# A change to a kernel

A Trainium2 kernel in Tile for eight cores. Each change is traced through the code before it is run; then its result is given, and at the end why.

## The inputs

From the reference program:

~~~python
D_MODEL = 1024
BATCH = 1
SEQ = 512
DEPTH = 2
POOL_WINDOWS = (2, 4, 8, 16)
N_POOL_GROUPS = len(POOL_WINDOWS)
POOL_WIDTH = D_MODEL
POOL_GROUP = POOL_WIDTH // N_POOL_GROUPS
SSD_EXPAND = 2
SSD_INNER = SSD_EXPAND * D_MODEL
SSD_HEAD_DIM = 64
SSD_HEADS = SSD_INNER // SSD_HEAD_DIM
SSD_GROUPS = 4
SSD_HEADS_PER_GROUP = SSD_HEADS // SSD_GROUPS
SSD_STATE = 128
SSD_CONV = 5
SSD_CHUNK = 128
SSD_CONV_CH = SSD_INNER + 2 * SSD_GROUPS * SSD_STATE
N_BRANCHES = 2
D_FF = 2816
FFN_CONV = 3
ALPHA = (2 * DEPTH) ** 0.25
BETA = (8 * DEPTH) ** -0.25
LN_EPS = 1e-5
RMS_EPS = 1e-5
IN_SPLITS = (POOL_WIDTH, POOL_WIDTH + SSD_INNER, POOL_WIDTH + SSD_INNER + SSD_CONV_CH,
             POOL_WIDTH + SSD_INNER + SSD_CONV_CH + 2 * SSD_HEADS)
IN_COLS = IN_SPLITS[-1] + N_BRANCHES * D_MODEL
kernel_name = 'hybrid_pool_ssd_convffn_encoder'
_drawn_inputs = setup_float32
def setup_float32(seed: int = 0) -> dict:
    key = jax.random.key(0)
    ks = jax.random.split(key, 21)
    nrm = lambda k, shp, sc: jax.random.normal(k, shp, jnp.float32) * sc
    L = DEPTH
    dt0 = jnp.exp(jax.random.uniform(ks[8], (L, 2, SSD_HEADS), jnp.float32,
                                     np.log(1e-3), np.log(1e-1)))
    return {
        'x': nrm(ks[0], (BATCH, SEQ, D_MODEL), 1.0),
        'w_in': nrm(ks[1], (L, D_MODEL, IN_COLS), D_MODEL ** -0.5),
        'pool_w': nrm(ks[2], (L, N_POOL_GROUPS, POOL_GROUP, POOL_GROUP), POOL_GROUP ** -0.5),
        'pool_scale': 1.0 + nrm(ks[3], (L, POOL_WIDTH), 0.02),
        'ssd_conv_w': nrm(ks[4], (L, SSD_CONV, SSD_CONV_CH), SSD_CONV ** -0.5),
        'ssd_conv_b': nrm(ks[5], (L, SSD_CONV_CH), 0.02),
        'a_log': jnp.log(jax.random.uniform(ks[6], (L, 2, SSD_HEADS), jnp.float32, 1.0, 16.0)),
        'dt_bias': dt0 + jnp.log(-jnp.expm1(-dt0)),
        'd_skip': 1.0 + nrm(ks[7], (L, SSD_HEADS), 0.02),
        'ssd_norm_g': 1.0 + nrm(ks[9], (L, SSD_INNER), 0.02),
        'w_ssd_proj': nrm(ks[10], (L, SSD_INNER, D_MODEL), SSD_INNER ** -0.5),
        'w_out': nrm(ks[11], (L, D_MODEL, D_MODEL), BETA * D_MODEL ** -0.5),
        'ln1_g': 1.0 + nrm(ks[12], (L, D_MODEL), 0.02),
        'ln1_b': nrm(ks[13], (L, D_MODEL), 0.02),
        'w_up': nrm(ks[14], (L, D_MODEL, 2 * D_FF), D_MODEL ** -0.5),
        'ffn_conv_w': nrm(ks[15], (L, FFN_CONV, 2 * D_FF), FFN_CONV ** -0.5),
        'ffn_conv_b': nrm(ks[16], (L, 2 * D_FF), 0.02),
        'w_down': nrm(ks[17], (L, D_FF, D_MODEL), BETA * D_FF ** -0.5),
        'ln2_g': 1.0 + nrm(ks[18], (L, D_MODEL), 0.02),
        'ln2_b': nrm(ks[19], (L, D_MODEL), 0.02),
    }
def setup_float32(seed=0):
    import zlib
    import numpy as np
    out = dict(_drawn_inputs(seed))
    spreads = {}
    factors = {'pool_scale': 8.0,
     'ssd_conv_b': 6.519,
     'd_skip': 8.0,
     'ssd_norm_g': 8.0,
     'ffn_conv_b': 6.077}
    for name, (base, spread) in spreads.items():
        noise = np.random.default_rng([zlib.crc32(name.encode()), seed]).standard_normal(out[name].shape)
        drawn = base * np.exp(spread * noise) if base else spread * noise
        out[name] = __import__('jax').numpy.asarray(drawn.astype(out[name].dtype))
    for name, factor in factors.items():
        out[name] = (out[name] * factor).astype(out[name].dtype)
    return out
def setup_inputs():
    return {k: jnp.asarray(v).astype(jnp.bfloat16) for k, v in setup_float32(0).items()}
~~~

## The kernel

This version passes the check below. Parts that the changes do not touch are left out, as marked.

~~~python
import numpy as np
import ml_dtypes
import concourse.bass as bass
from contextlib import ExitStack
from concourse import mybir
BF = mybir.dt.bfloat16
F32 = mybir.dt.float32
AF = mybir.ActivationFunctionType
OP = mybir.AluOpType
GROUPS = [list(range(8))]
L = 2
D = 1024
# ... lines 13 to 44 left out
def _consts():
    k = np.arange(128)
    ident = np.eye(128)
# ... lines 48 to 55 left out
A_PS = 18
NA = 19
# ... lines 58 to 61 left out
NB = 72
def kernel(tc, ins, outs):
# ... lines 64 to 66 left out
    ctab = nc.inline_tensor(_consts(), name="const_tab")
    V, S, G, T, SP = nc.vector, nc.scalar, nc.gpsimd, nc.tensor, nc.sync
    with ExitStack() as es:
        cp = es.enter_context(tc.sbuf_pool(name="const", bufs=1))
        wp = es.enter_context(tc.sbuf_pool(name="wts", bufs=1))
        ap = es.enter_context(tc.sbuf_pool(name="acts", bufs=1))
        tp = es.enter_context(tc.sbuf_pool(name="tmp", bufs=2))
        pmm = es.enter_context(tc.psum_pool(name="pmm", bufs=2))
        pw = es.enter_context(tc.psum_pool(name="pw", bufs=2))
        py = es.enter_context(tc.psum_pool(name="py", bufs=1))
        psm = es.enter_context(tc.psum_pool(name="psm", bufs=1))
        pf = es.enter_context(tc.psum_pool(name="pf", bufs=1))
        def mmp(shape, dt=F32, name="mmp"):
            return pmm.tile(shape, dt, name=name, tag="mm")
        def wps(shape, dt=F32, name="wps"):
            return pw.tile(shape, dt, name=name, tag="w")
        def sps(shape, dt=F32, name="sps"):
            return psm.tile(shape, dt, name=name, tag="s")
        def fps_(shape, dt=F32, name="fil"):
            return pf.tile(shape, dt, name=name, tag="f")
        def yps(t, shape, name):
            return py.tile(shape, F32, name=name, tag=f"y{t}")
        x_tok = ap.tile([128, 4, D], BF, name="x_tok", tag="bl")
# ... lines 90 to 96 stand in the diff
        tri = (tf, tb)
        strict = (sf, sb)
# ... lines 99 to 104 stand in the diff
        dtb = cp.tile([128, L, 8], BF, name="dtb")
        alg = cp.tile([128, L, 8], BF, name="alg")
        dsr = cp.tile([128, L * 4], BF, name="dsr")
        dcol = cp.tile([128, L, 2], F32, name="dcol")
        cw, cb_ = ins["ssd_conv_w"], ins["ssd_conv_b"]
        c0 = pid * 256
        cB = 2048 + pid * 128
        def load_early_rows():
            G.dma_start(out=rowsA[A_CWB : A_CWB + 5, :, :], in_=cw[:, :, bass.ds(cB, 128)].rearrange("l k c -> k l c"))
            G.dma_start(out=rowsA[A_CBB : A_CBB + 1, :, :], in_=cb_[:, bass.ds(cB, 128)].unsqueeze(0))
            for t in range(2):
                G.dma_start(
                    out=rowsA[A_CW + 5 * t : A_CW + 5 * t + 5, :, :],
                    in_=cw[:, :, bass.ds(c0 + 128 * t, 128)].rearrange("l k c -> k l c"),
                )
# ... lines 120 to 133 stand in the diff
            for r, n in ((B_L1G, "ln1_g"), (B_L1B, "ln1_b"), (B_L2G, "ln2_g"), (B_L2B, "ln2_b")):
                SP.dma_start(out=rowsB[r : r + 8, :, :], in_=ins[n][:, :].rearrange("l (k c) -> k l c", c=128))
            for gv in range(2):
                fo_ = pid * 352 + 2816 * gv
                fw, fb = ins["ffn_conv_w"], ins["ffn_conv_b"]
                for j in range(2):
                    r = B_FW + 6 * gv + 3 * j
                    SP.dma_start(
                        out=rowsB[r : r + 3, :, :], in_=fw[:, :, bass.ds(fo_ + 128 * j, 128)].rearrange("l k c -> k l c")
                    )
                r = B_FW2 + 3 * gv
                SP.dma_start(out=rowsB[r : r + 3, :, 0:96], in_=fw[:, :, bass.ds(fo_ + 256, 96)].rearrange("l k c -> k l c"))
                r = B_FB + 2 * gv
                SP.dma_start(out=rowsB[r : r + 2, :, :], in_=fb[:, bass.ds(fo_, 256)].rearrange("l (k c) -> k l c", c=128))
                r = B_FB2 + gv
                SP.dma_start(out=rowsB[r : r + 1, :, 0:96], in_=fb[:, bass.ds(fo_ + 256, 96)].unsqueeze(0))
# ... lines 150 to 153 left out
        colsA = cp.tile([128, L, NA], F32, name="colsA")
        colsB = cp.tile([128, L, NB], F32, name="colsB")
        nega = cp.tile([128, L, 8], F32, name="nega")
        w_in = ins["w_in"]
        def alloc_in(l):
            return dict(
                dt=wp.tile([128, 8, 64], BF, name=f"wdt{l}", tag="wdt"),
                B=wp.tile([128, 8, 128], BF, name=f"wB{l}", tag="wB"),
                xs=wp.tile([128, 8, 256], BF, name=f"wxs{l}", tag="wxs"),
                z=wp.tile([128, 8, 256], BF, name=f"wz{l}", tag="wz"),
                p=wp.tile([128, 8, 128], BF, name=f"wpl{l}", tag="wpl"),
                g0=wp.tile([128, 8, 128], BF, name=f"wg0{l}", tag="wg0"),
                g1=wp.tile([128, 8, 128], BF, name=f"wg1{l}", tag="wg1"),
                pm=wp.tile([128, 2, 128], BF, name=f"wpm{l}", tag="wpm"),
            )
# ... lines 169 to 177 stand in the diff
                ld("g0", 6208 + pid * 128, 128),
                ld("p", pid * 128, 128),
                SP.dma_start(out=w["pm"][:], in_=ins["pool_w"][l, 0, :, :].rearrange("(k p) c -> p k c", p=128)),
            ]
        def load_ssd(l):
            ws = wp.tile([128, 16, D], BF, name=f"wssd{l}", tag="wssd")
            r = []
            for q in range(8):
                r.append(
                    SP.dma_start(
                        out=ws[:, 2 * q : 2 * q + 2, :],
                        in_=ins["w_ssd_proj"][l, 256 * q : 256 * q + 256, :].rearrange("(k p) c -> p k c", p=128),
# ... lines 190 to 192 left out
        def load_out(l):
            wo = wp.tile([128, 8, D], BF, name=f"wout{l}", tag="wout")
            r = []
            for q in range(4):
                r.append(
# ... lines 198 to 203 left out
        def load_ffn(l):
            wu = wp.tile([128, 2, 8, 352], BF, name=f"wup{l}", tag="wup")
            wd = wp.tile([128, 3, D], BF, name=f"wdn{l}", tag="wdn")
            r = []
            for gv in range(2):
                r.append(
                    SP.dma_start(
                        out=wu[:, gv, :, :],
                        in_=ins["w_up"][l, :, bass.ds(pid * 352 + 2816 * gv, 352)].rearrange("(k p) c -> p k c", p=128),
                    )
                )
            r.append(SP.dma_start(out=wd[:, 0:2, :], in_=ins["w_down"][l, 0:256, :].rearrange("(k p) c -> p k c", p=128)))
            r.append(SP.dma_start(out=wd[0:96, 2, :], in_=ins["w_down"][l, 256:352, :]))
            return wu, wd, r
        def gate(loads, inst):
            for ld in loads:
                tc.add_manual_dep(
                    ld.ins,
                    inst.ins.name,
                    mybir.DependencyInfo(mybir.DependencyClass.Sync, mybir.DependencyReason.DATA),
                    reason="meter",
                )
        win = alloc_in(0)
        load_early_rows()
        load_in(0, win)
        SP.dma_start(out=ptb[:], in_=ptab[bass.ds(pid, 1), :, :].rearrange("o p (n c) -> (o p) n c", n=4))
# ... lines 230 to 232 left out
        pend, pend2 = ls, lo_
        def new_xT(nm):
            return ap.tile([128, 8, 512], BF, name=nm, tag="xT")
        xT = new_xT("xTi")
        for i in range(4):
            for q in range(2):
                ps = mmp([128, 4, 128], BF, name="xtp")
                for d in range(4):
                    T.transpose(ps[:, d, :], x_tok[:, i, 512 * q + 128 * d : 512 * q + 128 * d + 128], ident)
# ... lines 242 to 248 stand in the diff
            o = 0
            for base, w in parts:
# ... lines 251 to 257 stand in the diff
            ps = wps([128, NA], BF, name="rowsT")
# ... lines 259 to 268 stand in the diff
            for n, r in enumerate((B_L1G, B_L1B, B_L2G, B_L2B)):
                order(G.tensor_copy(lnx[:, n, :, :], colsB[:, l, r : r + 8].unsqueeze(2).to_broadcast([128, 8, 64])), after)
            return lnx
        def expand_ng(l, after):
            ngx = ap.tile([128, 2, 8, 64], BF, name=f"ngx{l}", tag="ngx")
            for t in range(2):
                order(
                    G.tensor_copy(
                        ngx[:, t, :, :], colsB[:, l, B_NG + t : B_NG + 16 : 2].unsqueeze(2).to_broadcast([128, 8, 64])
                    ),
                    after,
                )
            return ngx
        def cA(l, r):
            return colsA[:, l, r : r + 1]
        def cB_(l, r, w=128):
            return colsB[0:w, l, r : r + 1]
        def rhs_x(d):
            return xT[:, d, :]
        def in_half(ps, w, k0, h):
            lo, hi = HALF[h]
            first = None
            for d in range(8):
                last = T.matmul(
                    ps[:, lo:hi], w[:, d, k0 : k0 + 128], xT[:, d, lo:hi], start=(h == 0 and d == 0), stop=(d == 7),
# ... lines 294 to 297 left out
        def in_tile(w, k0, nm, alloc=mmp):
            ps = alloc([128, 512], name=nm)
            first, _ = in_half(ps, w, k0, 0)
            in_half(ps, w, k0, 1)
            return ps, first
        def table(func, *after):
            inst = S.activation(junk[:], eps[:], func)
# ... lines 305 to 325 stand in the diff
            return (eng or V).scalar_tensor_tensor(dst, th[:], 1.0, xh, OP.add, OP.mult)
        def conv_pe(ps, n, pc, dst):
            cin = tp.tile([128, 512], BF, name="cin", tag="cin", bufs=3)
            ci = S.copy(cin[:], ps[:])
            T.matmul(
                pc[:], dgc[:, 6 * n + 5, :], ones1.unsqueeze(1).to_broadcast([128, 4, 128]), start=True, stop=False,
                skip_group_check=True,
            )
            for k in (2, 0, 1, 3, 4):
                sft = k - 2
                a, b = ((-sft, 512), (0, 512 + sft)) if sft < 0 else ((0, 512 - sft), (sft, 512))
                T.matmul(
                    pc[:, a[0] : a[1]], dgc[:, 6 * n + k, :], cin[:, b[0] : b[1]], start=False, stop=(k == 4),
# ... lines 339 to 342 left out
        def warm(t, n):
            wt = fps_([128, 256], name="warm")
            for _ in range(n):
                T.matmul(wt[:], ident, t[:].rearrange("p d c -> p (d c)"), start=True, stop=True)
        def layer_norm(which, n, srcs, xo, lnx, splits, sfx, nwarm, last):
            gx, bx = lnx[:, 2 * which, :, 0:n], lnx[:, 2 * which + 1, :, 0:n]
            def tl(nm):
                return tp.tile([128, 8, n], BF, name=nm, tag=nm + sfx, bufs=1)
# ... lines 351 to 353 left out
            ds = [(8 // nd * q, 8 // nd * (q + 1)) for q in range(nd)]
# ... lines 355 to 375 left out
            si = S.activation(sd[:], var[:], AF.Sqrt, bias=eps[:])
            if last is not None:
                last(si)
            rs = tp.tile([128, n], F32, name="rs", tag="rs" + sfx, bufs=1)
            V.reciprocal(rs[:], sd[:])
            xn = ap.tile([128, 8, n], BF, name="xn", tag="xn" + sfx)
            for a, b in splits:
                V.tensor_tensor(
                    cg[:, :, a:b], cg[:, :, a:b], rs[:, a:b].unsqueeze(1).to_broadcast([128, 8, b - a]), OP.mult
                )
                V.tensor_tensor(xn[:, :, a:b], cg[:, :, a:b], bx[:, :, a:b], OP.add)
            return xn
        def allgather(xT, pieces):
            with tc.collective(
                replica_groups=GROUPS, shared_outs=[xT[:, :, lo:hi] for lo, hi, _ in pieces], sems=len(pieces)
            ) as cc:
                for k, (lo, hi, src) in enumerate(pieces):
                    i = cc.remote_dma_broadcast_einops(
                        xT[:, :, lo:hi], src, remote_sem=cc.sems[k], repeat="R p d f -> S p d (R f)"
# ... lines 395 to 401 stand in the diff
            return al
        ex = ap.tile([128, 16, 4], F32, name="ex", tag="ex")
        V.memset(ex[:], 0.0)
        for l in range(L):
            xo, _ = slice_x("xo", [(0, 32), (256, 32)])
            dps = sps([128, 4, 64], name="dps")
            def dt_tile(i):
                for d in range(8):
                    m = T.matmul(
                        dps[:, i, :], xT[:, d, 128 * i : 128 * i + 128], win["dt"][:, d, :],
# ... lines 412 to 414 left out
            psB = fps_([128, 512], name="psB")
            psX = [mmp([128, 512], name=f"psX{t}") for t in range(2)]
            if l == 0:
                for i in range(4):
                    last_dps = dt_tile(i)
                first_mm, _ = in_half(psB, win["B"], 0, 0)
# ... lines 421 to 445 left out
            dtv = tp.tile([128, 4, 2, 4], F32, name="dtv", tag="dtv")
# ... lines 447 to 458 left out
            T.matmul(cum[:, 2:4, :, :].rearrange("p d i h -> p i d h"), ones1, adt[:], start=True, stop=True)
            cumS = tp.tile([128, 4, 4, 4], F32, name="cumS", tag="cumS")
# ... lines 461 to 464 left out
            V.tensor_tensor(ex[:, 2:8:5, :], ex[:, 1:7:5, :], tof[:, 1:3, :], OP.add)
            V.tensor_tensor(ex[:, 8:14:5, :], ex[:, 9:15:5, :], tob[:, 1:3, :], OP.add)
            V.tensor_tensor(ex[:, 3:4, :], ex[:, 2:3, :], tof[:, 2:3, :], OP.add)
            V.tensor_tensor(ex[:, 12:13, :], ex[:, 13:14, :], tob[:, 1:2, :], OP.add)
            fac = tp.tile([128, 16, 4], F32, name="fac", tag="fac")
            S.activation(fac[:], ex[:], AF.Exp)
            for c in range(4):
                V.tensor_tensor(
                    fac[:, 5 * c : 4 * c + 4, :], fac[:, 5 * c : 4 * c + 4, :],
                    dtv[:, c, 0:1, :].to_broadcast([128, 4 - c, 4]), OP.mult,
                )
                if c:
                    V.tensor_tensor(
# ... lines 478 to 490 stand in the diff
                    G.tensor_tensor(
                        bl[:, c, dr, :, :], strict[dr].unsqueeze(1).to_broadcast([128, 4, 128]),
                        adt[:, c, dr, :].unsqueeze(2).to_broadcast([128, 4, 128]), OP.mult,
                    )
            for c in range(2):
                for dr in range(2):
# ... lines 497 to 506 stand in the diff
            ]
            zs = ap.tile([128, 2, 512], BF, name="zs", tag="zs")
            def z_tile(t, alloc, after):
                ps, f = in_tile(win["z"], 128 * t, "psZ", alloc)
                if after is not None:
                    order(f, after)
                th = tp.tile([128, 512], F32, name="th", tag="cacc", bufs=4)
# ... lines 514 to 519 stand in the diff
                for h in range(4):
                    for dr in range(2):
                        T.matmul(
                            wp_[:, h, :], bl[:, c, dr, h, :], tri[dr], start=(h == 0 and dr == 0),
                            stop=(h == 3 and dr == 1), skip_group_check=True,
                        )
                S.activation(Wd[:, c, :, :], wp_[:], AF.Exp)
            ef = ap.tile([128, 2, 2, 512], BF, name="ef", tag="ef")
            for dr in range(2):
                c_lo, c_hi = (1, 4) if dr == 0 else (0, 3)
                for t in range(2):
                    ep = wps([128, 512], name="efp")
                    for c in range(c_lo, c_hi):
                        T.matmul(
                            ep[:, 128 * c : 128 * c + 128],
                            adx[:, c, dr, 2 * t : 2 * t + 2, :].rearrange("p h q -> p (h q)"),
                            tri[dr],
                            start=True,
# ... lines 538 to 580 stand in the diff
            H = [ap.tile([128, 2, 256], BF, name=f"H{j}", tag=f"H{j}") for j in range(4)]
            for j in (1, 2, 3, 0):
                sp_ = wps([128, 2, 256], name="stp")
                for dr in range(2):
                    srcs = range(0, j) if dr == 0 else range(j + 1, 4)
                    for n, c in enumerate(srcs):
                        T.matmul(
                            sp_[:, dr, :], tokB[:, c, :], xv[c][:, j, :, :].rearrange("p h q -> p (h q)"),
# ... lines 589 to 591 left out
                S.copy(H[j][:, lo:hi, :], sp_[:, lo:hi, :])
            sc = ap.tile([128, 2, 4, 128], BF, name="sc", tag="sc")
            for dr in range(2):
                V.tensor_tensor(sc[:, dr, :, :], scs[:], tri[dr].unsqueeze(1).to_broadcast([128, 4, 128]), OP.mult)
            MT = ap.tile([128, 2, 4, 4, 128], BF, name="MT", tag="bl")
            for c in range(4):
                for dr in range(2):
                    (G if c == 3 else V).tensor_tensor(
                        MT[:, dr, c, :, :], Wd[:, c, :, :], sc[:, dr, c, :].unsqueeze(1).to_broadcast([128, 4, 128]), OP.mult
                    )
            dg = tp.tile([128, 2, 128], BF, name="dg", tag="dg")
            for t in range(2):
                V.tensor_scalar(dg[:, t, :], ident, dcol[:, l, t : t + 1], None, OP.mult)
            yt = [yps(t, [128, 512], f"y{t}") for t in range(2)]
            yo = ap.tile([128, 2, 2, 512], BF, name="yo", tag="adx")
            vv = [ap.tile([128, 512], BF, name=f"vv{t}", tag=f"vv{t}") for t in range(2)]
            vT = [ap.tile([128, 8, 64], BF, name=f"vT{t}", tag=f"vT{t}") for t in range(2)]
# ... lines 609 to 618 stand in the diff
                T.matmul(yt[t][:], dg[:, t, :], xsT[t][:], start=True, stop=False, skip_group_check=True)
            for t in range(2):
                for c in range(4):
                    sl = slice(128 * c, 128 * c + 128)
                    for dr in range(2):
                        for hh in range(2):
                            h = 2 * t + hh
                            lhs = xv[c][:, c, h, :] if dr == 0 else xb[c][:, h, :]
                            T.matmul(
                                yt[t][64 * hh : 64 * hh + 64, sl], lhs, MT[:, dr, c, h, :],
                                start=False, stop=False, skip_group_check=True,
                            )
            uo = ap.tile([128, 512], BF, name="uo", tag="own")
# ... lines 632 to 648 stand in the diff
                    last_yi = T.matmul(yt[t][:, fs], ident, yo[:, dr, t, fs], start=False, stop=(dr == 1), skip_group_check=True)
                last_vv = V.scalar_tensor_tensor(vv[t][:], yt[t][:], 0.5, zs[:, t, :], OP.mult, OP.mult)
            with tc.collective(replica_groups=GROUPS, shared_outs=[t[:] for t in vT], sems=2) as cc:
                for t in range(2):
                    i = cc.remote_dma_broadcast_einops(
                        vT[t][:].rearrange("p r (h f) -> p r h f", h=2), vv[t][:], remote_sem=cc.sems[t],
# ... lines 655 to 661 stand in the diff
                    T.matmul(
                        qps[:, i, :], ul[:, bass.ds(grp * 2 + t, 1), 128 * i : 128 * i + 128].rearrange("p o f -> p (o f)"),
                        win["pm"][:, t, :], start=(t == 0), stop=(t == 1),
# ... lines 665 to 670 stand in the diff
                    pps[:, 128 * i : 128 * i + 128], q[:, i, :], ptb[:, i, 8:136], start=(i == 0), stop=False,
                    skip_group_check=True,
                )
            for i in range(4):
                if i > 0:
                    T.matmul(
                        pps[:, 128 * i - 8 : 128 * i], q[:, i, :], ptb[:, i, 0:8], start=False, stop=True, skip_group_check=True
                    )
                if i < 3:
                    T.matmul(
# ... lines 681 to 707 stand in the diff
            pg = [tp.tile([128, 8, 64], BF, name="pg", tag="pg", bufs=3) for _ in range(4)]
            first_so = None
            for g in range(4):
                for kk in range(4):
                    k = 4 * g + kk
                    for d in range(8):
                        m = T.matmul(
                            so[g][:, d, :], wssd[:, k, 128 * d : 128 * d + 128], vg[:, kk % 2, 2 * g + kk // 2, :],
                            start=(kk == 0 and d == 0), stop=(kk == 3), skip_group_check=True,
                        )
                        first_so = first_so or m
                if g == 0:
                    for n in range(4):
                        for t in range(2):
                            for j in range(2):
                                T.matmul(
# ... lines 724 to 733 left out
                if g == 1:
                    for n in range(4):
                        for j in range(2):
                            T.matmul(
                                rsb[:, n, :], rsh[:, j, n : n + 1].to_broadcast([64, 128]), ident[0:64, 0:64],
                                start=(n == 0 and j == 0), stop=(j == 1), skip_group_check=True,
                            )
                    rsS = tp.tile([128, 4, 64], F32, name="rsS", tag="rsS", bufs=1)
                    S.copy(rsS[:], rsb[:])
            for g in range(4):
                for q in range(1 if g < 3 else 2):
                    ds = slice(0, 8) if g < 3 else slice(4 * q, 4 * q + 4)
                    nd = ds.stop - ds.start
                    V.tensor_tensor(
                        pg[g][:, ds, :], so[g][:, ds, :], rsS[:, g, :].unsqueeze(1).to_broadcast([128, nd, 64]), OP.mult
                    )
                    if g:
# ... lines 751 to 757 stand in the diff
                for k in range(8):
                    for d in range(4):
                        T.matmul(
# ... lines 761 to 776 stand in the diff
            pu = []
            for j in range(3):
                if j < 2:
                    pu.append([alloc_u[j]([128, 512], name="psU") for _ in range(2)])
                else:
                    pu.append([yps(q, [128, 512], "psU") for q in range(2)])
            last_mm = [None]
            def up(j, h):
# ... lines 785 to 787 left out
                for gv in range(2):
                    for d in range(8):
                        m = T.matmul(
                            pu[j][gv][:w, lo:hi], wup[:, gv, d, o : o + w], xT[:, d, lo:hi],
# ... lines 792 to 797 left out
                for gv in range(2):
                    ps = pu[j][gv]
# ... lines 800 to 826 left out
            def exchange(h):
                with tc.collective(
                    replica_groups=GROUPS, shared_outs=[rc[h][:, :, 4 * p : 4 * p + 4, :] for p in range(2)], sems=2
                ) as cc:
                    for p in range(2):
                        dst = rc[h][:, :, 4 * p : 4 * p + 4, :]
                        i = cc.remote_dma_broadcast_einops(
                            dst, dn[h][:, 4 * p : 4 * p + 4, :], remote_sem=cc.sems[p], rearrange="R p d (S f) -> S p R d f"
# ... lines 835 to 896 left out
            for h in range(2):
# ... lines 898 to 900 left out
                if l + 1 < L:
                    allgather(nxT, [(lo, hi, xn[h][:])])
                else:
                    fa = wp.tile([n, 8, 1024], BF, name=f"fa{h}", tag=("wout", "wssd")[h])
                    with tc.collective(replica_groups=GROUPS, shared_outs=[fa[:]], sems=1) as cc:
                        fo = ap.tile([n, 8, 128], BF, name=f"fo{h}", tag=("ef", "adx")[h])
                        fps = wps([n, 8, 128], BF, name="fps")
                        for d in range(8):
                            T.transpose(fps[:, d, :], xn[h][:, d, :], ident)
                        V.tensor_copy(fo[:], fps[:])
                        i = cc.remote_dma_broadcast_einops(
                            fa[:], fo[:].rearrange("p d c -> p (d c)"), remote_sem=cc.sems[0], repeat="R p f -> S p R f"
                        )
                        cc.wait_inc(cc.sems[0], i, acquire=[fa[:]])
                    SP.dma_start(out=out[0, lo:hi, :].rearrange("(r p) f -> p r f", p=n), in_=fa[:])
            if l + 1 < L:
                xT = nxT
# ... lines 918 to 924 stand in the diff
~~~

## The check

Each version is built for the chip and then run in the instruction-level simulator with its race detector on. The run must end, and the outputs must be finite and agree with the reference within bounds. A version can fail by a data race, a semaphore race, a deadlock, NaN or inf, wrong values, a read of memory that it has not written, or a refusal by the build. The simulator fills memory that was never written with NaN and refuses most reads of bytes that still belong to an earlier tile. Tile gives a tile its slot at its first write; tiles of one tag take their slots in the order in which the code first writes them, while other ready work may be reordered; a deadlock over slots is found when the kernel is built. The race detector takes semaphore waits and drains, with what follows from them, as order. Queue order serves between TensorE's matmuls and transposes, except in the row-tile case below; on another engine it does not order a compute instruction's write after an earlier compute instruction's read, whatever the distance. It also counts as data races, when nothing orders them, two engines on one PSUM bank and 32-partition quadrant, reads included; two matmuls from different row tiles of one tiling mode into one bank and quadrant; and two Pool instructions in which different Q7 cores both read or both write the same 16 partitions, the cores being counted from each operand's start partition. A wait on an engine's compute instruction covers its earlier compute instructions. Most reads of SBUF or PSUM bytes last written under another tensor's name are refused, padding included.

## Change 1, to the kernel above

~~~diff
--- before.py
+++ after.py
@@ -90,7 +90,7 @@
         cst = cp.tile([128, 8, 128], BF, name="cst")
         S.dma_start(out=cst[:, 0, :], in_=ctab[:, 0:128])
         for i in range(4):
-            SP.dma_start(out=x_tok[:, i, :], in_=ins["x"][0, 128 * i : 128 * i + 128, :])
+            (S if i % 2 else SP).dma_start(out=x_tok[:, i, :], in_=ins["x"][0, 128 * i : 128 * i + 128, :])
         pid = nc.partition_id()
         grp = pid // 2
         ident, tf, tb, sf, sb, ones1, onesD, onesG = [cst[:, i, :] for i in range(8)]
@@ -99,6 +99,7 @@
         eps = cp.tile([128, 1], F32, name="eps")
         junk = cp.tile([128, 1], F32, name="junk")
         V.memset(eps[:], EPS)
+        S.activation(junk[:], eps[:], AF.Exp)
         rowsA = cp.tile([NA, L, 128], BF, name="rowsA")
         rowsB = cp.tile([NB, L, 128], BF, name="rowsB")
         V.memset(rowsB[:], 0.0)
@@ -120,14 +121,16 @@
             G.dma_start(
                 out=rowsA[A_CB : A_CB + 2, :, :], in_=cb_[:, bass.ds(c0, 256)].rearrange("l (k c) -> k l c", c=128)
             )
-            S.dma_start(out=rowsA[A_PS : A_PS + 1, :, :], in_=ins["pool_scale"][:, :].unsqueeze(0))
-            S.dma_start(out=cst[:, 1:8, :], in_=ctab[:, 128:1024].rearrange("p (n c) -> p n c", n=7))
-            S.dma_start(out=dtb[:], in_=ins["dt_bias"][:, :, :].rearrange("l d h -> (l d h)").partition_broadcast(128))
-            S.dma_start(out=alg[:], in_=ins["a_log"][:, :, :].rearrange("l d h -> (l d h)").partition_broadcast(128))
-            S.dma_start(out=dsr[:], in_=ins["d_skip"][:, :].rearrange("l h -> (l h)").partition_broadcast(128))
+        def finish_rows():
             dv = dsr[:].rearrange("p (l h) -> p l h", l=L)
             V.tensor_copy(dcol[0:64, :, :], dv[0:64, :, 0:4:2])
             V.tensor_copy(dcol[64:128, :, :], dv[64:128, :, 1:4:2])
+        def load_small():
+            SP.dma_start(out=rowsA[A_PS : A_PS + 1, :, :], in_=ins["pool_scale"][:, :].unsqueeze(0))
+            SP.dma_start(out=cst[:, 1:8, :], in_=ctab[:, 128:1024].rearrange("p (n c) -> p n c", n=7))
+            SP.dma_start(out=dtb[:], in_=ins["dt_bias"][:, :, :].rearrange("l d h -> (l d h)").partition_broadcast(128))
+            SP.dma_start(out=alg[:], in_=ins["a_log"][:, :, :].rearrange("l d h -> (l d h)").partition_broadcast(128))
+            SP.dma_start(out=dsr[:], in_=ins["d_skip"][:, :].rearrange("l h -> (l h)").partition_broadcast(128))
         ptb = cp.tile([128, 4, 144], BF, name="ptb")
         def load_late_rows():
             SP.dma_start(out=rowsB[B_NG : B_NG + 16, :, :], in_=ins["ssd_norm_g"][:, :].rearrange("l (k c) -> k l c", c=128))
@@ -169,9 +172,13 @@
         def load_in(l, w):
             def ld(k, off, n):
                 return SP.dma_start(out=w[k][:], in_=w_in[l, :, bass.ds(off, n)].rearrange("(k p) c -> p k c", p=128))
-            return [
+            r = [
                 SP.dma_start(out=w["dt"][:], in_=w_in[l, :, 6144:6208].rearrange("(k p) c -> p k c", p=128)),
                 ld("B", 3072 + cB, 128),
+            ]
+            if l == 0:
+                load_small()
+            return r + [
                 ld("xs", 3072 + c0, 256),
                 ld("z", 1024 + c0, 256),
                 ld("g1", 7232 + pid * 128, 128),
@@ -242,7 +249,12 @@
                 if q == 0:
                     V.tensor_copy(xT[:, 4 * q : 4 * q + 4, 128 * i : 128 * i + 128], ps[:])
                 else:
-                    S.copy(xT[:, 4 * q : 4 * q + 4, 128 * i : 128 * i + 128], ps[:])
+                    last_xcp = S.copy(xT[:, 4 * q : 4 * q + 4, 128 * i : 128 * i + 128], ps[:])
+        def order(inst, a):
+            tc.add_manual_dep(
+                inst.ins, a.ins.name,
+                mybir.DependencyInfo(mybir.DependencyClass.NoSync, mybir.DependencyReason.DATA), reason="act table order",
+            )
         def slice_x(nm, parts):
             n = sum(p[1] for p in parts)
             t = ap.tile([128, 8, n], BF, name=nm, tag=f"xo{n}")
@@ -251,7 +263,8 @@
                 i = V.tensor_copy(t[:, :, o : o + w], xT[:, :, bass.ds(base + pid * w, w)])
                 o += w
             return t, i
-        S.activation(nega[:], alg[:], AF.Exp)
+        finish_rows()
+        order(S.activation(nega[:], alg[:], AF.Exp), last_xcp)
         V.tensor_scalar(nega[:], nega[:], -1.0, None, OP.mult)
         rowsT = []
         for l in range(L):
@@ -259,10 +272,10 @@
             rowsT.append(T.transpose(ps[:], rowsA[:, l, :], ident[0:NA, 0:NA]))
             V.tensor_scalar(colsA[:, l, 0:A_PS], ps[:, 0:A_PS], 0.5, None, OP.mult)
             V.tensor_copy(colsA[:, l, A_PS:NA], ps[:, A_PS:NA])
-        def late_cols(after_pe, after_v):
+        def late_cols(after_v):
             for l in range(L):
                 ps = sps([128, NB], BF, name="rowsT2")
-                order(T.transpose(ps[:], rowsB[:, l, :], ident[0:NB, 0:NB]), after_pe)
+                T.transpose(ps[:], rowsB[:, l, :], ident[0:NB, 0:NB])
                 order(V.tensor_copy(colsB[:, l, :], ps[:]), after_v)
         def expand_ln(l, after):
             lnx = ap.tile([128, 4, 8, 64], BF, name=f"lnx{l}", tag="lnx")
@@ -305,21 +318,20 @@
             for a in after:
                 order(inst, a)
             return inst
-        def order(inst, a):
-            tc.add_manual_dep(
-                inst.ins, a.ins.name,
-                mybir.DependencyInfo(mybir.DependencyClass.NoSync, mybir.DependencyReason.DATA), reason="act table order",
-            )
         def build_diags(l, eng, after=None):
             dgc = ap.tile([128, 18, 128], BF, name=f"dgc{l}", tag="dgc")
             for n, (w, b) in enumerate(((A_CWB, A_CBB), (A_CW, A_CB), (A_CW + 5, A_CB + 1))):
                 for k in range(6):
                     col = w + k if k < 5 else b
-                    i = eng.tensor_scalar(dgc[:, 6 * n + k, :], ident, colsA[:, l, col : col + 1], None, OP.mult)
+                    e = eng or (S if n else V)
+                    if e is S:
+                        i = S.activation(dgc[:, 6 * n + k, :], ident, AF.Copy, scale=colsA[:, l, col : col + 1])
+                    else:
+                        i = e.tensor_scalar(dgc[:, 6 * n + k, :], ident, colsA[:, l, col : col + 1], None, OP.mult)
                     if after is not None:
                         order(i, after)
             return dgc
-        dgc = build_diags(0, V)
+        dgc = build_diags(0, None)
         def silu_from_half(xh, dst, eng=None):
             th = tp.tile([128, 512], F32, name="th", tag="cacc", bufs=4)
             S.activation(th[:], xh, AF.Tanh)
@@ -395,7 +407,7 @@
                     )
                     cc.wait_inc(cc.sems[k], i, acquire=[xT[:, :, lo:hi]])
         def pair_gather(src, nm):
-            al = ap.tile([128, 8, 512], BF, name=nm, tag="agb")
+            al = (ap if nm == "bcA" else wp).tile([128, 8, 512], BF, name=nm, tag="agb" if nm == "bcA" else "wup")
             with tc.collective(replica_groups=GROUPS, shared_outs=[al[:]], sems=1) as cc:
                 i = cc.remote_dma_broadcast_einops(al[:], src[:], remote_sem=cc.sems[0], repeat="R p f -> S p R f")
                 cc.wait_inc(cc.sems[0], i, acquire=[al[:]])
@@ -478,13 +490,14 @@
                         fac[:, 4 * c : 5 * c, :], fac[:, 4 * c : 5 * c, :],
                         dtv[:, c, 1:2, :].to_broadcast([128, c, 4]), OP.mult,
                     )
-            bcT = [ap.tile([128, 512], BF, name=f"bcT{n}", tag=f"bcT{n}") for n in range(2)]
             own = ap.tile([128, 512], BF, name="own", tag="own")
             xsT = [ap.tile([128, 512], BF, name=f"xsT{n}", tag=f"xsT{n}") for n in range(2)]
             ci, own_i = conv_pe(psB, 0, yps(0, [128, 512], "cpsB"), own[:])
             order(exp_ld, ci)
             gate(pend, own_i)
             al = pair_gather(own, "bcA")
+            def bc(n, sl):
+                return al[:, bass.ds(grp + 4 * n, 1), sl].rearrange("p o f -> p (o f)")
             bl = ap.tile([128, 4, 2, 4, 128], BF, name="bl", tag="bl")
             for c in (2, 3):
                 for dr in range(2):
@@ -497,10 +510,13 @@
                     for h in range(4):
                         V.tensor_scalar(bl[:, c, dr, h, :], strict[dr], adt[:, c, dr, h : h + 1], None, OP.mult)
             adx = ap.tile([128, 4, 2, 4, 64], BF, name="adx", tag="adx")
-            G.tensor_copy(
+            adx_i = G.tensor_copy(
                 adx[:].rearrange("p i d h q -> p (i d h) q"),
                 adt[:].rearrange("p i d h -> p (i d h)").unsqueeze(2).to_broadcast([128, 32, 64]),
             )
+            if l == 0:
+                late_cols(own_i)
+            ngx = expand_ng(l, adx_i)
             xsi = [
                 conv_pe(psX[t], 1 + t, sps([128, 512], name="cpsX") if t == 0 else yps(1, [128, 512], "cpsX"), xsT[t][:])[1]
                 for t in range(2)
@@ -514,6 +530,31 @@
                 S.activation(th[:], ps[:], AF.Tanh, scale=0.5)
                 return V.scalar_tensor_tensor(zs[:, t, :], th[:], 1.0, ps[:], OP.add, OP.mult)
             zsi = [z_tile(0, mmp, None)]
+            tokx = ap.tile([128, 4, 256], BF, name="tokx", tag="tokx")
+            tokB = ap.tile([128, 4, 128], BF, name="tokB", tag="tokB")
+            xv = [ap.tile([128, 4, 4, 64], BF, name=f"xv{c}", tag=f"xv{c}") for c in range(4)]
+            xb = [ap.tile([128, 4, 64], BF, name=f"xb{c}", tag=f"xb{c}") for c in range(4)]
+            tps = wps([128, 4, 256], BF, name="tps")
+            for g in range(2):
+                for c in (2 * g, 2 * g + 1):
+                    for t in range(2):
+                        T.transpose(tps[:, c, 128 * t : 128 * t + 128], xsT[t][:, 128 * c : 128 * c + 128], ident)
+                S.copy(tokx[:, 2 * g : 2 * g + 2, :], tps[:, 2 * g : 2 * g + 2, :])
+            for c in range(4):
+                xh = tokx[:, c, :].rearrange("p (h q) -> p h q", h=4)
+                gj = (c + 2) % 4
+                for js in ([slice(0, gj), slice(gj + 1, 4)] if 0 < gj < 3 else [slice(0, 3) if gj == 3 else slice(1, 4)]):
+                    nj = js.stop - js.start
+                    V.tensor_tensor(
+                        xv[c][:, js, :, :],
+                        xh.unsqueeze(1).to_broadcast([128, nj, 4, 64]),
+                        fac[:, 4 * c + js.start : 4 * c + js.stop, :].unsqueeze(3).to_broadcast([128, nj, 4, 64]),
+                        OP.mult,
+                    )
+                G.tensor_tensor(
+                    xv[c][:, gj, :, :], xh, fac[:, 4 * c + gj, :].unsqueeze(2).to_broadcast([128, 4, 64]), OP.mult
+                )
+                last_xb = G.tensor_tensor(xb[c][:], xh, dtv[:, c, 1, :].unsqueeze(2).to_broadcast([128, 4, 64]), OP.mult)
             Wd = ap.tile([128, 4, 4, 128], BF, name="Wd", tag="Wd")
             for c in range(4):
                 wp_ = wps([128, 4, 128], name="wdec")
@@ -538,43 +579,14 @@
                             stop=True,
                         )
                     S.activation(ef[:, dr, t, 128 * c_lo : 128 * c_hi], ep[:, 128 * c_lo : 128 * c_hi], AF.Exp)
-            tokx = ap.tile([128, 4, 256], BF, name="tokx", tag="tokx")
-            tokB = ap.tile([128, 4, 128], BF, name="tokB", tag="tokB")
-            xv = [ap.tile([128, 4, 4, 64], BF, name=f"xv{c}", tag=f"xv{c}") for c in range(4)]
-            xb = [ap.tile([128, 4, 64], BF, name=f"xb{c}", tag=f"xb{c}") for c in range(4)]
-            tps = wps([128, 4, 256], BF, name="tps")
-            for g in range(2):
-                for c in (2 * g, 2 * g + 1):
-                    for t in range(2):
-                        T.transpose(tps[:, c, 128 * t : 128 * t + 128], xsT[t][:, 128 * c : 128 * c + 128], ident)
-                S.copy(tokx[:, 2 * g : 2 * g + 2, :], tps[:, 2 * g : 2 * g + 2, :])
-            for c in range(4):
-                xh = tokx[:, c, :].rearrange("p (h q) -> p h q", h=4)
-                gj = (c + 2) % 4
-                for js in ([slice(0, gj), slice(gj + 1, 4)] if 0 < gj < 3 else [slice(0, 3) if gj == 3 else slice(1, 4)]):
-                    nj = js.stop - js.start
-                    V.tensor_tensor(
-                        xv[c][:, js, :, :],
-                        xh.unsqueeze(1).to_broadcast([128, nj, 4, 64]),
-                        fac[:, 4 * c + js.start : 4 * c + js.stop, :].unsqueeze(3).to_broadcast([128, nj, 4, 64]),
-                        OP.mult,
-                    )
-                G.tensor_tensor(
-                    xv[c][:, gj, :, :], xh, fac[:, 4 * c + gj, :].unsqueeze(2).to_broadcast([128, 4, 64]), OP.mult
-                )
-                last_xb = G.tensor_tensor(xb[c][:], xh, dtv[:, c, 1, :].unsqueeze(2).to_broadcast([128, 4, 64]), OP.mult)
-            bcc = [
-                V.tensor_copy(bcT[n][:], al[:, bass.ds(grp + 4 * n, 1), :].rearrange("p o f -> p (o f)")) for n in range(2)
-            ]
-            for i in zsi:
-                order(i, bcc[1])
             scp = wps([128, 4, 128], name="scp")
             tpb = wps([128, 4, 128], BF, name="tpb")
             for c in range(4):
                 sl = slice(128 * c, 128 * c + 128)
-                T.matmul(scp[:, c, :], bcT[0][:, sl], bcT[1][:, sl], start=True, stop=True)
+                T.matmul(scp[:, c, :], bc(0, sl), bc(1, sl), start=True, stop=True)
             for c in range(4):
-                last_tps = T.transpose(tpb[:, c, :], bcT[0][:, 128 * c : 128 * c + 128], ident)
+                last_tps = T.transpose(tpb[:, c, :], bc(0, slice(128 * c, 128 * c + 128)), ident)
+            zsi.append(z_tile(1, mmp, last_tps))
             scs = tp.tile([128, 4, 128], BF, name="scs", tag="cin", bufs=3)
             S.copy(scs[:], scp[:])
             S.copy(tokB[:], tpb[:])
@@ -609,10 +621,10 @@
             for t in range(2):
                 for dr in range(2):
                     c_lo, c_hi = (1, 4) if dr == 0 else (0, 3)
-                    op = wps([128, 512], name="yoff")
+                    op = mmp([128, 512], name="yoff")
                     for c in range(c_lo, c_hi):
                         sl = slice(128 * c, 128 * c + 128)
-                        T.matmul(op[:, sl], H[c][:, dr, 128 * t : 128 * t + 128], bcT[1][:, sl], start=True, stop=True)
+                        T.matmul(op[:, sl], H[c][:, dr, 128 * t : 128 * t + 128], bc(1, sl), start=True, stop=True)
                     fs = slice(128 * c_lo, 128 * c_hi)
                     last_yo = V.tensor_tensor(yo[:, dr, t, fs], op[:, fs], ef[:, dr, t, fs], OP.mult)
             for t in range(2):
@@ -632,17 +644,6 @@
             ps, _ = in_tile(win["p"], 0, "psP", fps_)
             S.copy(uo[:], ps[:])
             ul = pair_gather(uo, "plA")
-            z_tile(1, mmp, last_tps)
-            gs = ap.tile([128, 2, 512], BF, name="gs", tag="gs")
-            gt = []
-            for n, k in enumerate(("g1", "g0")):
-                ps, f = in_tile(win[k], 0, "psG", fps_)
-                order(f, last_tps)
-                th = tp.tile([128, 512], F32, name="th", tag="cacc", bufs=4)
-                ti = S.activation(th[:], ps[:], AF.Tanh, scale=0.5)
-                g = gs[:, 0, :] if n == 0 else tp.tile([128, 512], BF, name="g0s", tag="g0s", bufs=1)[:]
-                G.tensor_scalar(g, th[:], 0.5, 0.5, OP.mult, OP.add)
-                gt.append(g)
             for t in range(2):
                 for dr in range(2):
                     fs = slice(128, 512) if dr == 0 else slice(0, 384)
@@ -655,7 +656,6 @@
                         rearrange="R p (h S f) -> S p R h f", sizes={"h": 2, "f": 32}
                     )
                     cc.wait_inc(cc.sems[t], i, acquire=[vT[t][:]])
-            sq_load = table(AF.Sqrt, ti)
             qps = fps_([128, 4, 128], name="qps")
             for i in range(4):
                 for t in range(2):
@@ -665,6 +665,18 @@
                     )
             q = tp.tile([128, 4, 128], BF, name="q", tag="q", bufs=1)
             S.copy(q[:], qps[:])
+            gs = ap.tile([128, 2, 512], BF, name="gs", tag="gs")
+            gt = []
+            def gate_tile(n, k):
+                ps, f = in_tile(win[k], 0, "psG", mmp)
+                order(f, last_yi)
+                th = tp.tile([128, 512], F32, name="th", tag="cacc", bufs=4)
+                ti = S.activation(th[:], ps[:], AF.Tanh, scale=0.5)
+                g = gs[:, 0, :] if n == 0 else tp.tile([128, 512], BF, name="g0s", tag="g0s", bufs=1)[:]
+                G.tensor_scalar(g, th[:], 0.5, 0.5, OP.mult, OP.add)
+                gt.append(g)
+                return ti
+            gate_tile(0, "g1")
             pps = fps_([128, 512], name="pps")
             for i in range(4):
                 T.matmul(
@@ -681,27 +693,26 @@
                         pps[:, 128 * i + 128 : 128 * i + 136], q[:, i, :], ptb[:, i, 136:144], start=False, stop=True,
                         skip_group_check=True,
                     )
+            ti = gate_tile(1, "g0")
             pp = tp.tile([128, 512], BF, name="pp", tag="pp", bufs=1)
-            S.activation(pp[:], pps[:], AF.Copy, scale=cA(l, A_PS))
+            pp_i = S.activation(pp[:], pps[:], AF.Copy, scale=cA(l, A_PS))
             gs_fin = V.tensor_tensor(gs[:, 1, :], pp[:], gt[1], OP.mult)
+            sq_load = table(AF.Sqrt, ti, pp_i)
             gT = ap.tile([128, 8, 2, 64], BF, name="gT", tag="gT")
             with tc.collective(replica_groups=GROUPS, shared_outs=[gT[:]], sems=1) as cc:
                 (r,) = cc.sems
                 i = cc.remote_dma_broadcast_einops(gT[:].rearrange("p r k (h f) -> p r k h f", h=2), gs[:], remote_sem=r, rearrange="R p k (h S f) -> S p R k h f", sizes={"h": 2, "f": 32})
                 cc.wait_inc(r, i, acquire=[gT[:]])
-            if l == 0:
-                late_cols(last_yi, last_yo)
-            ngx = expand_ng(l, last_xb)
-            lnx = expand_ln(l, last_xb)
+            lnx = expand_ln(l, gs_fin)
             vg = tp.tile([128, 2, 8, 64], BF, name="vg", tag="vg", bufs=1)
             sqv = []
             for t in range(2):
                 vg_i = V.tensor_tensor(vg[:, t, :, :], vT[t][:], ngx[:, t, :, :], OP.mult)
-                order(gs_fin, vg_i)
+                if t == 0:
+                    gate(pend2, vg_i)
                 s2 = ap.tile([128, 8, 64], BF, name="sqv", tag=f"vv{t}")
                 order(S.activation(s2[:], vT[t][:], AF.Square), sq_load)
                 sqv.append(s2)
-            gate(pend2, vg_i)
             so = [yps(g, [128, 8, 64], f"so{g}") if g < 2 else wps([128, 8, 64], name=f"so{g}") for g in range(4)]
             ssq = sps([64, 4], name="ssq")
             rsb = fps_([128, 4, 64], name="rsb")
@@ -751,7 +762,7 @@
                         V.tensor_tensor(pg[g][:, ds, :], pg[g][:, ds, :], pg[g - 1][:, ds, :], OP.add)
             mg = [tp.tile([128, 4, 64], BF, name=f"mg{q}", tag=f"mg{q}", bufs=1) for q in range(2)]
             for q in range(2):
-                V.tensor_tensor(mg[q][:], pg[3][:, 4 * q : 4 * q + 4, :], gT[:, 4 * q : 4 * q + 4, 0, :], OP.mult)
+                mg_i = V.tensor_tensor(mg[q][:], pg[3][:, 4 * q : 4 * q + 4, :], gT[:, 4 * q : 4 * q + 4, 0, :], OP.mult)
                 V.tensor_tensor(mg[q][:], mg[q][:], gT[:, 4 * q : 4 * q + 4, 1, :], OP.add)
             mix = [mmp([128, 4, 64], name=f"mix{q}") for q in range(2)]
             for q in range(2):
@@ -761,16 +772,15 @@
                             mix[q][:, d, :], wout[:, k, 512 * q + 128 * d : 512 * q + 128 * d + 128], mg[k // 4][:, k % 4, :],
                             start=(k == 0 and d == 0), stop=(k == 7), skip_group_check=True,
                         )
-            if l == 0:
-                wup, wdn, lf = load_ffn(0)
-                gate(lf, first_so)
-            else:
-                gate(lf, first_so)
+            wup, wdn, lf = load_ffn(l)
+            gate(lf, mg_i)
             xn = layer_norm(
                 0, 64, [m[:] for m in mix], xo, lnx, [(0, 32), (32, 64)], "m", 34, lambda si: table(AF.Gelu, si)
             )
             xT = new_xT("xTm")
             allgather(xT, [(0, 256, xn[:, :, 0:32]), (256, 512, xn[:, :, 32:64])])
+            if l + 1 < L:
+                nxt_dgc = build_diags(l + 1, G)
             hT = [ap.tile([128, 512], BF, name=f"hT{j}", tag=f"xv{j}") for j in range(3)]
             first_up = None
             alloc_u = (mmp, wps, None)
@@ -918,7 +928,6 @@
                 win = nxt
                 wssd, ls = load_ssd(l + 1)
                 wout, lo_ = load_out(l + 1)
-                wup, wdn, lf = load_ffn(l + 1)
                 gate(ls[0:3], first_up)
                 pend, pend2 = ls[3:], lo_
-                dgc = build_diags(l + 1, G, vg_i)
+                dgc = nxt_dgc
~~~

### Trace

1. The diff in order.
- `x_tok` loads alternate between S and SP queues. An Exp activation on `junk` is added.
- The small loads move into `load_small` on SP, called inside `load_in(0)`. The `dcol` copies move to `finish_rows`.
- `order` is defined earlier. `last_xcp` is recorded, and `nega` is ordered behind it.
- `late_cols` loses its PE edge. `build_diags(0, None)` uses V for n=0 and S for n=1,2.
- `pair_gather` puts "plA" in pool `wp`, tag `wup`; "bcA" stays in `agb`.
- `bcT` goes, replaced by `bc(n, sl)`, a register-indexed view of `al`.
- `late_cols` and `expand_ng` move up behind the first conv. The token block moves ahead of `Wd`.
- `z_tile(1)` moves up. `yoff` moves from tag `w` to `mm`.
- The gates become `gate_tile`, in `mm`. The Sqrt load and `lnx` are reordered.
- `gate(pend2, ...)` uses the first `vg_i`. `load_ffn(l)` is called in each layer behind `mg_i`. `build_diags(l+1, G)` moves after the middle allgather.

2. Start-up. Does anything read a constant before the program writes it? `load_in(0, win)` comes after `dtb`, `alg`, `dsr`, `rowsA` and `cst` exist, and the `l == 0` branch calls `load_small()`. The first reader of `dsr` is `finish_rows()`, placed after the x transposes; `alg` is read by the `nega` activation after it. The x transposes need only `ident`, which is `cst[:, 0, :]` with its own S load. `rowsA` still gets 19 rows: 5+1, 10, 2 and `A_PS` at 18. No printed read precedes its writer. Lines 150-153 are unseen and nothing is rested on them.

3. The new `S.activation(junk[:], eps[:], AF.Exp)` follows `V.memset(eps[:], EPS)`, so its input exists and the dependency is cross-engine and tracked. Later `table` calls rewrite `junk`, a tracked write pair. `order(S.activation(nega...), last_xcp)` points backwards to the copy of i=3, q=1, which was traced earlier, so no cycle forms.

4. Diagonals on ScalarE. `S.activation(dgc[:, 6 * n + k, :], ident, AF.Copy, scale=colsA[:, l, col : col + 1])` has SBUF operands and a [128,1] F32 scale; the Trainium skill's ScalarE page allows scale as a per-partition pointer operand. With zero bias the result is ident times the column, as V computed it. All 18 indices are covered: n=0 on V gives 0 to 5, n=1,2 on S give 6 to 17. `colsA` is written just above.

5. Does "plA" sharing `wup` collide? The tile is 8·512·2 = 8192 bytes; `wup` is 2·8·352·2 = 11264 bytes, so the slot does not grow. First writes run plA(0), wup(0), plA(1), wup(1). This needs the old end-of-layer `load_ffn(l + 1)` gone, or wup(1) would precede plA(1); the diff deletes it. wup(0) loads wait on `mg_i`, and the slot waits on the `qps` matmuls that read `ul`; those do not depend on FFN weights. plA(1) waits on the layer-0 up matmuls, which precede layer 1's input. No loop of waits.

6. A remote core writes plA(1) into this core's slot. Could it land while wup(0) is still read here? The tile is named in `shared_outs=[al[:]]`, so the collective holds the peers' writes until the slot is free. The former slot was rewritten by peers through the same declaration. `wd` has its own tag, untouched.

7. Of the two pair gathers, `agb` now holds only bcA. Its readers are the `scp` matmuls, the `tpb` transposes and `yoff`. The view `al[:, bass.ds(grp + 4 * n, 1), sl]` has rows 0..3 for n=0 and 4..7 for n=1, inside 8. Shape after rearrange is [128,128]. TensorE reading SBUF at a register offset is legal in form: `ul` is sliced that way as a matmul operand. bc(0) is stationary and bc(1) moving, as `bcT` was. The old V copy's wait on the gather now falls to the matmuls, through the tracked read of `al`.

8. `late_cols(own_i)` in tag `s`, one buffer. Order there in layer 0, up to ssq: dps, the cum tile if it is there (left out), rowsT2 twice, cpsX, then ssq. Could rowsT2 hold the slot for ever? Its V copy waits on `own_i`, which comes from psB and `cpsB` in y0, not from tag s. Its transpose waits on `rowsB` loads. Would those stand behind a gated SP load? `gate(pend, own_i)` waits only for `own_i`. Loads in `pend2` wait on `vg_i`, and `vg_i` already needed `ngx`, hence `colsB`, hence `rowsB`, so that cycle would have stood in the earlier version too. No new edge closes one.

9. `ngx = expand_ng(l, adx_i)` reads `colsB` after `late_cols` wrote both layers. In layer 1 its slot waits for layer 0's `vg` multiplies. It is a full 128-partition Pool copy, start partition 0, so the core split matches its neighbours.

10. The token block. `fac`, `dtv` and `xsT` precede it. Tag `w`, two slots: tps, four wdec, four efp, scp, tpb, four stp, then so2 and so3. Each is drained by S, or for so by V; tps needs `xsT` only. `last_xb` loses its printed users but nothing needs them.

11. Tag `mm`, two slots, from psX0 to psU: psX0, psX1, psZ0, psZ1, four yoff, psG, psG, mix0, mix1, psU. Every wait points backwards.

12. Tag `f`, up to rsb: psB, psP, qps, pps, rsb. The gate matmuls between use mm. No circular hold. `cacc` has four buffers; `th` of z and gates are read by V and G and released.

13. `gt`: `gate_tile(0)` appends gs[:, 0], `gate_tile(1)` appends g0s before `gs_fin` reads `gt[1]`. `gs` is fully written, halves by G and V, before the broadcast. `table(AF.Sqrt, ti, pp_i)` follows both; Squares follow it. `gs_fin` no longer waits on `vg_i`, and the new edge of `lnx` to `gs_fin` runs backwards only.

14. `gate(pend2, vg_i)` at t=0 holds wout loads; their reader is mix, later. `gate(lf, mg_i)` holds FFN loads for `up`, later. `mg_i` needs `so`, which needs wssd gated on `own_i` or `first_up`, not on wup of this layer.

15. `nxt_dgc = build_diags(l + 1, G)` writes the single `dgc` slot after this layer's convs, all traced earlier. `dgc = nxt_dgc` sits under `l + 1 < L`, so it is defined in l=0. `conv_pe` reads the rebound name.

16. Weighing. No fault was met on the printed lines. The riskiest access is plA's remote write into the slot that wup uses; `shared_outs=[al[:]]` with the per-layer `load_ffn(l)` order closes it. A slot deadlock in `mm` or `s` is the next concern, and steps 8 and 11 find only backward waits. The forecast is that the version passes.

Verdict before the run: it passes the check (chance of passing: 84 in 100).

### Result

The version passed the check.

## Why change 1 passed

A near version deadlocked:

~~~text
concourse.bass_interp.DeadlockException: Deadlock detected!
Core 0, ins I-1613, InstDMACopy from kernel.py::205 deadlocked waiting for instruction I-2175, InstTensorTensor from kernel.py::710 to complete in instruction I-1613
Core 0, ins I-1614, InstDMACopy from kernel.py::205 deadlocked waiting for instruction I-2175, InstTensorTensor from kernel.py::710 to complete in instruction I-1614
Core 0, ins I-1619, InstDMACopy from kernel.py::217 deadlocked waiting for instruction I-2365, InstTensorTensor from kernel.py::765 to complete in instruction I-1619
[cut]
~~~

From that version to this one:

~~~diff
--- before.py
+++ after.py
@@ -773,6 +773,5 @@
                             start=(k == 0 and d == 0), stop=(k == 7), skip_group_check=True,
                         )
-            if l == 0:
-                wup, wdn, lf = load_ffn(0)
+            wup, wdn, lf = load_ffn(l)
             gate(lf, mg_i)
             xn = layer_norm(
@@ -930,5 +929,4 @@
                 wssd, ls = load_ssd(l + 1)
                 wout, lo_ = load_out(l + 1)
-                wup, wdn, lf = load_ffn(l + 1)
                 gate(ls[0:3], first_up)
                 pend, pend2 = ls[3:], lo_
~~~

The riskiest spot is the single-buffer `wup` slot, shared by "plA" (8192 bytes) and `wu` (11264 bytes). Tile gives slots in the code's order of first writes. With `load_ffn(l)` inside each layer that order is plA(0), wup(0), plA(1), wup(1). Each holder's readers then depend only on earlier holders: the `qps` matmuls read plA before the FFN loads are needed, and layer 0's `up` matmuls read wup(0) before layer 1.

The near version kept `wup, wdn, lf = load_ffn(l + 1)` at the end of layer 0, so wup(1) came before plA(1). Its loads are held by `gate(lf, mg_i)` of layer 1, and the message shows a `w_up` load (I-1619) waiting for the `mg_i` multiply (I-2365). `mg_i` needs `gT`, hence `gs_fin`, `pp`, `qps` and plA(1), which waits for wup(1)'s readers. The cycle closes.

I-1613 and I-1614 are `load_out` copies waiting for the `vg_i` multiply (I-2175). The printed part shows neither why that multiply has not run nor the plA link.

Before change 1 the early load was safe because "plA" lived in tag `agb`. The rule is Tile's first-write slot order, applied to the code; the message agrees with it as far as it is printed.

On a chip. No chip run of this version is shown, and a pass in the simulator leaves that open.

The trace in hindsight. The forecast was right. Step 5 decided it: it listed plA(0), wup(0), plA(1), wup(1) and stated that with the old `load_ffn(l + 1)` "wup(1) would precede plA(1)", exactly the near version's deadlock. Recounted: 8192 and 11264 bytes, 19 rows of `rowsA`, 18 diagonals, all right on the printed lines. Step 10's list of tag `w` is incomplete: among others, by `alloc_u = (mmp, wps, None)` the two `psU` tiles of j=1 follow so3, and in the last layer the `fps` tiles come after them. They stand behind so2 and so3, so their waits also point backwards and the forecast is untouched. Step 6 rested on a builder guess, that `shared_outs` holds peers' writes until the slot is free; the run reported no race there. Step 8 allowed for a left-out cum tile, and step 2 left lines 150-153 unread. The pass settles the slot-deadlock doubts of steps 8 and 11, since a deadlock over slots is found when the kernel is built.

To carry over. When a tile moves into a single-buffer tag of another tile, list the first writes of that tag over all layers in code order, and check that no holder's loads or readers wait on work that needs the next holder.
